# A change to a kernel

A Trainium2 kernel in raw Bass. Each change is traced through the code before it is run; then its result is given, and at the end why.

## The inputs

From the reference program:

~~~python
D_MODEL = 1024
BATCH = 1
SEQ = 512
DEPTH = 1
MEM_LEN = 256
HEAD_DIM = 64
NSA_HEADS = 16
NSA_KV_GROUPS = 4
NSA_HPG = NSA_HEADS // NSA_KV_GROUPS
CMP_LEN = 32
CMP_STRIDE = 16
CMP_HIDDEN = 256
SEL_BLOCK = 64
SEL_TOPK = 8
WINDOW = 512
Q_BLOCK = 128
ROPE_THETA = 500000.0
ROPE_DIM = HEAD_DIM // 4
RNN_WIDTH = D_MODEL
RNN_BLOCKS = 16
RNN_BLOCK_DIM = RNN_WIDTH // RNN_BLOCKS
CONV_WIDTH = 4
RGLRU_C = 8.0
XATTN_HEADS = 4
XATTN_WIDTH = XATTN_HEADS * HEAD_DIM
D_FF = 4 * D_MODEL
N_BRANCHES = 3
RMS_EPS = 1e-6
NSA_Q = NSA_HEADS * HEAD_DIM
NSA_KV = NSA_KV_GROUPS * HEAD_DIM
NSA_GATES = NSA_HEADS * 3
IN_WIDTHS = (NSA_Q, NSA_KV, NSA_KV, NSA_KV, NSA_KV, NSA_KV, NSA_KV, NSA_GATES,
             RNN_WIDTH, RNN_WIDTH, XATTN_WIDTH, N_BRANCHES * D_MODEL)
D_IN = sum(IN_WIDTHS)
DEPTH_2 = 2
SSM_WIDTH = 512
SSM_GROUP = 16
SSM_GROUPS = SSM_WIDTH // SSM_GROUP
SSM_STATE = 64
LOG_DT_MIN = math.log(1e-3)
LOG_DT_MAX = math.log(1e-1)
ATTN_HEADS = 8
D_FF_2 = 2816
def setup_inputs(seed=0):
    out = dict(first_inputs(seed))
    for name, value in second_inputs(seed + 1).items():
        if name != "x":
            out[name + "_2"] = value
    return out
def setup_inputs(seed=0):
    import zlib
    import numpy as np
    out = dict(_drawn_inputs(seed))
    spreads = {}
    factors = {'g_mix': 7.248,
     'cmp_pos_k': 8.0,
     'cmp_pos_v': 28.111,
     'b_rg_a': 8.0,
     'b_rg_i': 8.0,
     'g_mem': 8.0,
     'g_mlp': 2.957,
     'g_final': 2.69,
     'mod_b_2': 2.959,
     'norm_pre_2': 4.381,
     'norm_post_2': 5.799,
     'ssm_a_re_2': 64.0,
     'ssm_a_im_2': 12.371,
     'ssm_log_dt_2': 17.417,
     'ssm_b_re_2': 22.168,
     'ssm_b_im_2': 27.854,
     'ssm_c_re_2': 24.095,
     'ssm_c_im_2': 24.708}
    for name, (base, spread) in spreads.items():
        noise = np.random.default_rng([zlib.crc32(name.encode()), seed]).standard_normal(out[name].shape)
        drawn = base * np.exp(spread * noise) if base else spread * noise
        out[name] = __import__('jax').numpy.asarray(drawn.astype(out[name].dtype))
    for name, factor in factors.items():
        out[name] = (out[name] * factor).astype(out[name].dtype)
    return out
~~~

## The kernel

This version passes the check below. Parts that the changes do not touch are left out, as marked.

~~~python
import itertools
import math
from contextlib import ExitStack
import numpy as np
import concourse.bass as bass
from concourse import mybir
F32 = mybir.dt.float32
F32R = mybir.dt.float32r
BF16 = mybir.dt.bfloat16
ALU = mybir.AluOpType
ACT = mybir.ActivationFunctionType
AX = mybir.AxisListType
NEG = -1e30
EPS = 1e-6
SC = 0.125
# ... lines 16 to 21 left out
    at = 0
# ... lines 23 to 29 left out
NPR = _cols(PR, [("g_mix", 8), ("g_mlp", 8), ("g_final", 8), ("g_mem", 8), ("conv_w", 32), ("conv_b", 8),
                 ("b_a", 8), ("b_i", 8), ("lam", 8), ("mod_b", 144), ("npre", 48), ("npost", 48), ("c", 8),
                 ("fb", 16), ("are", 64), ("aim", 64), ("ldt", 64), ("pos_k", 16), ("pos_v", 16)])
class Done:
    def __init__(self, tag, sem, marks):
        self.tag, self.sem, self.n, self.marks = tag, sem, 0, marks
    def up(self, *names):
        self.n += 1
        for x in names:
            self.marks[x] = (self.tag, self.n)
        return self.sem, 1
# ... lines 41 to 43 left out
    def now(self):
        return self.sem, self.n
# ... lines 46 to 50 left out
        self.m = min(w, 128)
        self.cols = kts * w
SSM_STEPS = [("u", 0)] * 12 + [("h", 0)] + [("f", 0)] * 3 + [
# ... lines 54 to 59 stand in the diff
    S = []
    def add(name, srcs, kts, w, **kw):
        S.append(Stage(name, srcs, kts, w, **kw))
# ... lines 63 to 71 left out
    add("mk", [A["w_mk"]], 8, 256, raw=True, n=256)
# ... lines 73 to 99 left out
    before = None
    for st in S:
        st.b = [b + g for g in range(len(st.srcs))]
        b += len(st.srcs)
        st.o = []
        st.split = []
        st.ahead = []
# ... lines 107 to 112 left out
        st.first = not st.raw and (before is None or before.raw)
        before = st
    for st, nx in zip(S, S[1:] + [None]):
        for g in range(len(st.srcs)):
            more = (st, g + 1) if g + 1 < len(st.srcs) else (nx, 0) if nx is not None and not nx.raw else None
            st.ahead.append(None if st.raw else more)
    return {st.name: st for st in S}, S
def program(nc, A, out, marks_in):
    marks = {}
    ctx = ExitStack()
    with ctx:
        def sb(name, shape, dt=F32):
            return ctx.enter_context(nc.sbuf_tensor(name, shape, dt))
        def sem(name):
            return ctx.enter_context(nc.semaphore(name))
        TE, AC, DV, PO = [Done(x, sem(f"{x}_done"), marks) for x in ("pe", "act", "dve", "pool")]
        dones = {d.tag: d for d in (TE, AC, DV, PO)}
        def at(*name):
            if marks_in is None:
                return TE.sem, 1
            tag, n = marks_in[name]
            return dones[tag].sem, n
        cf = sb("cf", [128, NCF])
        cb_ = sb("cb", [128, NCB], BF16)
        pr = sb("pr", [128, NPR])
        hT = sb("hT", [128, 8, 512])
        XH = sb("XH", [128, 8, 512], F32R)
# ... lines 140 to 150 stand in the diff
        st = sb("st", [128, 80])
        with nc.sbuf_tensor("HH", [128, 8, 512], F32R) as HH, nc.sbuf_tensor("HL", [128, 8, 512], F32R) as HL, \
                nc.sbuf_tensor("YT", [128, 8, 512], F32) as YT:
            pass
        with nc.sbuf_tensor("lower", [128, 4096], F32), nc.sbuf_tensor("GH", [128, 4, 512], F32R) as GH, \
                nc.sbuf_tensor("GL", [128, 4, 512], F32R) as GL:
            pass
        BIG = sb("BIG", [128, 16384])
        banks = [ctx.enter_context(nc.psum_tensor(f"pb{i}", [128, 512], F32)) for i in range(8)]
        w_landed = [sem(f"w_landed{i}") for i in range(3)]
        mod_landed = [sem(f"mod_landed{i}") for i in range(2)]
        const_landed, x_landed, w2_landed, rg_landed, mem_landed, xo_landed = [sem(n) for n in (
# ... lines 163 to 170 stand in the diff
            o, n = CF[name]
            return cf[0:rows, o + a:o + (n if b is None else b)]
        def cbf(name, a=0, b=None, rows=128):
            o, n = CB[name]
            return cb_[0:rows, o + a:o + (n if b is None else b)]
        def p(name, i=0, n=1, rows=128):
            o, _ = PR[name]
            return pr[0:rows, o + i:o + i + n]
        def big(at_, *shape):
            n = math.prod(shape)
            v = BIG[:, at_:at_ + n]
            if len(shape) == 2:
                return v.rearrange("p (a b) -> p a b", a=shape[0])
            return v
        def last_mm(name):
            return at("mm", st_of[name].o[-1][-1])
        qT = big(0, 8, 512)
        ksd = big(4096, 4, 512)
        kwd = big(6144, 4, 512)
        V = big(8192, 4, 512)
        yrnn = big(10240, 8, 512)
        kvd = [big(10240, 4, 512), big(12288, 4, 512)]
        kcT = big(14336 + 256, 124)
        Vc = big(14336 + 384, 4, 64)
        gate = big(14336 + 640, 4, 48)
        hcmp = [big(14336 + 832, 2, 124), big(14336 + 1080, 2, 124)]
        w2s = [big(14336 + 1328, 2, 128), big(14336 + 1584, 2, 64)]
        PcTs = [big(14336 + 832 + 512 * i, 512) for i in range(2)]
        PcS = big(14336 + 1856, 124)
        qx = cf[:, CF["ropeC"][0]:CF["ropeC"][0] + 1024].rearrange("p (a b) -> p a b", a=2)
        XP = [big(4096 + 516 * i, 516) for i in range(2)]
        wrg = big(14336, 2048).rearrange("p (a k n) -> p a k n", a=2, k=8)
        memT = big(6144, 8, 256)
        wxo = big(14336, 4, 512)
        kx = big(5376, 2, 256)
        Vx = big(8192, 2, 256)
        ox = big(8704, 2, 512)
        yx = big(4096, 8, 512)
        ym = yrnn
        csil = cols[:, 0:8]
        sp4, u1, u2, u3, nsp8 = [cols[:, 16 + 8 * i:24 + 8 * i] for i in range(5)]
        def newc(i, n=8):
            return cols[:, 64 + i:64 + i + n]
# ... lines 214 to 228 stand in the diff
        craw = wt
        dmask, ksb, mt2 = mreg[:, 0:512], mreg[:, 512:1024], mreg[:, 1024:2048]
        free0 = CF["ropeC"][0]
        Rr, Ri, Rs = [cf[:, free0 + 288 * i:free0 + 288 * i + 288].rearrange("p (g k) -> p g k", g=32) for i in range(3)]
# ... lines 233 to 238 stand in the diff
            eng.wait_ge(lag_stored, 16 * 8 * (l + 1))
            for x in answer_stored:
                eng.wait_ge(x, 16 * 2 * (l + 1))
        def nsa_unit(n):
# ... lines 243 to 245 left out
            b0 = 64 * (h % 2)
            w = 128 * (i + 1)
            ql = qT[b0:b0 + 64, h // 2, i * 128:(i + 1) * 128]
            br = [(ql, ksd[b0:b0 + 64, g, 0:w], w, True, False, lambda kb: V[:, kb, g * 64:(g + 1) * 64]),
                  (ql, kwd[b0:b0 + 64, g, 0:w], w, True, True, lambda kb: V[:, kb, 256 + g * 64:256 + (g + 1) * 64])]
            return dict(i=i, br=br, b0=b0, dst=ql, gates=gate[:, i, 3 * h + 1:3 * h + 3],
                        extra=(Vc[0:31, g, :], PcTs[n4 % 2][0:31, j * 128:(j + 1) * 128], n4))
        def cross_unit(n):
            h, i = n // 4, n % 4
            b0 = 64 * (h % 2)
# ... lines 256 to 268 stand in the diff
            for d in dones.values():
                if d is not own and (marks_in is None or marks_in[("bar", i, d.tag)][1] > 0):
                    eng.wait_ge(*at("bar", i, d.tag))
# ... lines 272 to 275 left out
        def _(sp):
            sp.dma_start(cf[:, :], A["cf"]).then_inc(const_landed, 16)
            sp.dma_start(BIG[:, 0:NCB], A["cb"]).then_inc(const_landed, 16)
            sp.dma_start(pr[:, :], A["pr"]).then_inc(const_landed, 16)
# ... lines 280 to 309 left out
            for s, g in blocks:
                ahead(s.b[g])
                if s.name == "qx":
# ... lines 313 to 317 left out
                    sp.dma_start(big(14336, 2048), A["w_rg"]).then_inc(rg_landed, 16)
# ... lines 319 to 330 left out
        def _(pe):
# ... lines 332 to 351 left out
            def wide_gemm(s, xh, xl, xw):
                tiles = s.o[0] + s.o[1]
                for t, half in ((0, 0), (1, 0), (0, 1), (1, 1), (2, 1), (3, 1), (2, 0), (3, 0)):
# ... lines 355 to 361 left out
                    for k in range(4):
# ... lines 363 to 365 left out
                        cs, dst, fin = slice(512 * k, 512 * k + 512), banks[o % 2][:, :], not first and k == 3
# ... lines 367 to 380 left out
            def gemm(s, xh, xl=None, xw=None):
# ... lines 382 to 385 left out
                for g, b in enumerate(s.b):
# ... lines 387 to 392 left out
                    for t, o in enumerate(s.o[g]):
                        if o >= 2:
                            pe.wait_ge(*at("ev", o - 2))
                        for k in range(kts):
# ... lines 397 to 399 left out
                            if s.tok:
                                dst, cs = banks[o % 2][:, 0:w], slice(k * w, (k + 1) * w)
# ... lines 402 to 408 left out
                            else:
                                dst, cs = banks[o % 2][0:s.m, 0:n], slice(k * w + t * 128, k * w + t * 128 + s.m)
# ... lines 411 to 423 left out
            def run(s, xh, xl=None, xw=None, after=None):
                for whole in gemm(s, xh, xl, xw):
                    if whole:
                        if after is not None:
                            after()
                        tick()
# ... lines 430 to 459 left out
                                                p_tile(n, j)[:, kb * 128:(kb + 1) * 128], c("ident"))
                    x.then_inc(*TE.up(("turn", kind, n, j)))
            def values(kind, n, u):
                b0 = u["b0"]
# ... lines 464 to 478 left out
            def attend(kind, units, between=None, job=None):
                for n, u in enumerate(units):
                    if between is not None:
                        between(n)
                    scores(kind, n, u)
                    if n >= 2:
                        values(kind, n - 2, units[n - 2])
                    if n >= 1:
                        turn(kind, n - 1, units[n - 1])
                    tick()
                    if job is not None:
                        next(job, None)
                n = len(units)
                values(kind, n - 2, units[n - 2])
                turn(kind, n - 1, units[n - 1])
                values(kind, n - 1, units[n - 1])
# ... lines 495 to 548 left out
            def cmp_scores(n):
# ... lines 550 to 554 left out
                for j in (0, 2, 1, 3):
                    h = 4 * g + j
                    b0 = 64 * (h % 2)
# ... lines 558 to 571 left out
                    x = nc.tensor.transpose(banks[2][0:31, j * 128:(j + 1) * 128], PcS[:, j * 31:(j + 1) * 31], c("ident"))
# ... lines 573 to 588 left out
            def gates(j):
# ... lines 590 to 666 left out
            def ffn(l, f):
# ... lines 668 to 670 left out
                extra = ssm_build(l) if f == 0 else iter(())
# ... lines 672 to 692 left out
            def turn_u(l, ft):
                pe.wait_ge(*at("ev", st_of[("u", l)].o[1][1]))
                if ft > 0:
                    pe.wait_ge(*at("u8", l, ft - 1))
                if ft == 0:
                    pe.wait_ge(perm_landed, 16)
# ... lines 699 to 703 left out
                x.then_inc(*TE.up(("ssm_a", l, ft)))
# ... lines 705 to 732 left out
            def turn_y(l, ft):
                for half in range(2):
                    pe.wait_ge(*at("ty", l, ft, half))
                if ft > 0:
                    pe.wait_ge(*at("gy", l, ft - 1))
# ... lines 738 to 743 stand in the diff
                pre(r)
                jobs = {"u": gemm(st_of[("u", l)], XH, XL, xw(r)), "f": gemm(st_of[("f", l)], XH, XL),
                        "v": gemm(st_of[("mv", l)], XH, XL)}
                for what, ft in SSM_STEPS:
                    if what in jobs:
                        next(jobs[what])
                    elif what == "a":
                        turn_u(l, ft)
                    elif what == "b":
                        drive(l, ft)
                    elif what == "c":
                        answer(l, ft)
                    elif what == "d":
                        turn_y(l, ft)
                tiles = itertools.count()
                def turn_f():
                    tile = next(tiles)
                    if tile == 0:
                        pe.wait_ge(*at("f_in", l))
                        for t in range(4):
                            x = nc.tensor.transpose(banks[4][:, 8 * t:8 * t + 8], tmps[6][0:8, t * 128:(t + 1) * 128],
                                                    c("ident")[0:8, 0:8])
                        x.then_inc(*TE.up(("f_out", l)))
                    if tile == 8:
                        pe.wait_ge(*at("log_f", l))
                        for t in range(4):
# ... lines 770 to 782 stand in the diff
                post(r)
                ffn(l, 1)
        @block.scalar
        def _(act):
# ... lines 787 to 791 left out
            act.wait_ge(*AC.now())
            actf(u1, u1, ACT.Exp, scale=-1.0).then_inc(*AC.up(("lam_exp",)))
            def hi(s, g):
# ... lines 795 to 798 left out
                actf(whl[i % 2][0][:, 0:s.cols], wslots[b % 3][:, 0:s.cols], ACT.Copy).then_inc(*AC.up(("hi", b)))
            def evict(s, fn, ahead=True):
# ... lines 801 to 811 left out
            def run(s, fn):
                for _ in evict(s, fn):
                    pass
# ... lines 815 to 823 left out
            def root(r, n, bank=3, done=None):
                act.wait_ge(*(done or at("sq_mm", r, 7)))
                actf(rcol[:, 0:n // 128], banks[bank][:, 0:n // 128], ACT.Sqrt, bias=c("eps")).then_inc(*AC.up(("root", r)))
                act.wait_ge(*at("spread", r))
                act.wait_ge(*at("rst_old", r))
                actf(rst[:, 0:n], banks[4][:, 0:n], ACT.Copy).then_inc(*AC.up(("rst", r)))
            def high(r, k, x, dst, *free):
                for f in free:
                    act.wait_ge(*f)
                actf(dst[:, k, :], x, ACT.Copy).then_inc(*AC.up(("xh", r, k)))
# ... lines 834 to 838 left out
            def copy_to(dst):
                def fn(j, o, bank):
                    act.wait_ge(*at("mm", o))
                    actf(dst(j), bank[:, 0:dst(j).shape[-1]], ACT.Copy).then_inc(*AC.up(("ev", o)))
# ... lines 843 to 848 left out
            def rope_in(first, scale):
                def fn(j, o, bank):
                    r = first + j
                    act.wait_ge(*at("mm", o))
                    if r >= 2:
                        act.wait_ge(*at("rope_out", r - 2))
                    actf(tmps[2 * (r % 2)][:, :], bank[:, :], ACT.Copy, scale=scale).then_inc(
                        *AC.up(("ev", o), ("rope_in", r)))
# ... lines 857 to 880 left out
            def soft(kind, n, u):
# ... lines 882 to 884 left out
                for j, (ql, kr, w, masked, pad, vf) in enumerate(u["br"]):
# ... lines 886 to 888 left out
                    actf(p_tile(n, j)[:, 0:w], banks[3 + j][:, 0:w], ACT.Exp, bias=base[:, j:j + 1],
                         accum_out=base[:, 4 + j:5 + j]).then_inc(*AC.up(("exp", kind, n, j)))
# ... lines 891 to 902 left out
            def attend(kind, units, between=None, job=None):
                for n, u in enumerate(units):
                    if between is not None:
                        between(n)
                    soft(kind, n, u)
                    if n >= 2:
                        result(kind, n - 2, units[n - 2])
                    if n >= 1:
                        turned(kind, n - 1, units[n - 1])
                    if job is not None:
                        next(job, None)
                n = len(units)
                result(kind, n - 2, units[n - 2])
                turned(kind, n - 1, units[n - 1])
                result(kind, n - 1, units[n - 1])
# ... lines 918 to 1109 left out
            def ffn(l, f, before):
# ... lines 1111 to 1113 left out
                extra = ssm_build(l) if f == 0 else iter(())
# ... lines 1115 to 1137 left out
            for l in range(2):
# ... lines 1139 to 1141 left out
                def u_out(at_, o, bank):
# ... lines 1143 to 1145 left out
                    actf(ut[:, :, at_, :], bank[:, :].rearrange("p (g n) -> p g n", g=32), ACT.Copy).then_inc(*AC.up(("ev", o)))
                def f_out(j, o, bank):
                    act.wait_ge(*at("mm", o))
                    actf(tmps[6][0:8, :], bank[0:8, :], ACT.Copy).then_inc(*AC.up(("ev", o), ("f_in", l)))
                jobs = {"u": evict(st_of[("u", l)], u_out), "f": evict(st_of[("f", l)], f_out),
                        "v": evict(st_of[("mv", l)], copy_to(lambda j: Vt[:, j, :]), ahead=False)}
                for what, ft in SSM_STEPS:
                    if what in jobs:
                        next(jobs[what])
                    elif what == "a":
                        act.wait_ge(*at("ssm_a", l, ft))
                        actf(U8[:, ft, :], banks[2][:, :], ACT.Copy).then_inc(*AC.up(("u8", l, ft)))
# ... lines 1158 to 1161 left out
                    elif what == "c":
                        for half in range(2):
# ... lines 1164 to 1166 left out
                            actf(ty[:, :, 64 * half:64 * half + 64].rearrange("p j (g n) -> p j g n", g=4),
                                 banks[5 + half][0:64, :].rearrange("p (g j n) -> p j g n", g=4, j=8), ACT.Copy).then_inc(
                                *AC.up(("ty", l, ft, half)))
                    elif what == "d":
                        gy = tmps[4 + ft % 2]
                        act.wait_ge(*at("ssm_d", l, ft))
                        if ft >= 2:
                            act.wait_ge(*at("gl", l, "y", ft - 2))
                        actf(gy[:, :].rearrange("p (c j) -> p c j", j=8), banks[7][:, :].rearrange("p (j c) -> p c j", j=8),
                             ACT.Gelu_apprx_tanh).then_inc(*AC.up(("gy", l, ft)))
                        act.wait_ge(*AC.now())
                        actf(GH[:, ft, :], gy[:, :], ACT.Copy).then_inc(*AC.up(("gh", l, "y", ft)))
                def glu_out(at_, o, bank):
                    j = 2 * (at_ // 4) + at_ % 2
                    act.wait_ge(*at("mm", o))
                    if at_ % 4 < 2:
                        if j >= 2:
                            act.wait_ge(*at("glu", l, j - 2))
                        actf(tmps[j % 2][:, :], bank[:, :], ACT.Copy).then_inc(*AC.up(("ev", o)))
                    else:
                        actf(ya[:, j, :], bank[:, :], ACT.Sigmoid).then_inc(*AC.up(("ev", o), ("glu_gate", l, j)))
                tiles = 0
                for whole in evict(st_of[("glu", l)], glu_out, ahead=False):
                    tiles += whole
                    if whole and tiles == 3:
                        act.wait_ge(*at("f_x", l))
# ... lines 1193 to 1215 stand in the diff
                    if at_ >= 4:
                        act.wait_ge(*at("gated2", l, at_ - 4))
                    actf(tmps[at_ % 4][:, :], bank[:, :], ACT.Sigmoid).then_inc(*AC.up(("ev", o), ("mg_gate", l, at_)))
# ... lines 1219 to 1222 left out
                def mo_out(j, o, bank):
                    act.wait_ge(*at("mm", o))
                    actf(Y[:, j, :], bank[:, :], ACT.Copy).then_inc(*AC.up(("ev", o)))
                    y_square(r, j, AC.now())
# ... lines 1227 to 1230 left out
        def _(dve):
            v = nc.vector
            tt, ts, stt = v.tensor_tensor, v.tensor_scalar, v.scalar_tensor_tensor
# ... lines 1234 to 1237 left out
            def own():
                dve.wait_ge(*DV.now())
            def log1p_tail(o, a, b, d):
                ts(b, a, 2.0, None, ALU.add).then_inc(*DV.up())
# ... lines 1242 to 1248 left out
                ts(o, b, 1.0 / 15, 1.0 / 13, ALU.mult, ALU.add).then_inc(*DV.up())
                for i in (11, 9, 7, 5, 3, 1):
# ... lines 1251 to 1253 left out
                    ts(o, d, 1.0 / i, None, ALU.add).then_inc(*DV.up())
# ... lines 1255 to 1257 left out
                ts(o, o, 2.0, None, ALU.mult).then_inc(*DV.up())
# ... lines 1259 to 1261 left out
            ts(u1, p("lam", 0, 8), -1.0, 0.0, ALU.mult, ALU.max).then_inc(*DV.up())
# ... lines 1263 to 1288 left out
            def lo(s, g):
                b, i = s.b[g], s.split[g]
                dve.wait_ge(*at("hi", b))
                h, low = whl[i % 2]
# ... lines 1293 to 1307 left out
            def run(s, fn=None):
                for whole in evict(s, fn):
                    if whole:
                        tick()
# ... lines 1312 to 1335 left out
            def k_out(r):
                rope(r, 512, r % 2, c("ropeS"))
                dst = (ksd, kwd)[r // 2]
# ... lines 1339 to 1395 left out
            def scale(kind, n, u):
# ... lines 1397 to 1417 left out
            def attend(kind, units, between=None, job=None):
                for n, u in enumerate(units):
                    if between is not None:
                        between(n)
                    top(kind, n, u)
                    if n >= 1 and len(u["br"]) > 1:
                        turned(kind, n - 1, units[n - 1])
                    scale(kind, n, u)
                    tick()
                    if job is not None:
                        next(job, None)
                if len(u["br"]) > 1:
                    turned(kind, n, u)
# ... lines 1431 to 1547 left out
            def pre(r):
# ... lines 1549 to 1556 left out
                def low(k):
# ... lines 1558 to 1567 left out
            def post(r, res):
# ... lines 1569 to 1575 left out
                def pair(k):
# ... lines 1577 to 1590 left out
            def ssm_build(l):
# ... lines 1592 to 1703 left out
                X, Z = g32(craw[:, 0:512]), g32(craw[:, 512:1024])
# ... lines 1705 to 1806 left out
            def ffn(l, f):
# ... lines 1808 to 1810 left out
                extra = ssm_build(l) if f == 0 else iter(())
# ... lines 1812 to 1831 left out
            for l in range(2):
# ... lines 1833 to 1838 left out
                for what, ft in SSM_STEPS:
# ... lines 1840 to 1845 left out
                    elif what == "b":
# ... lines 1847 to 1865 left out
                            dve.wait_ge(*at("ssm_zero", l))
                        old = [x.rearrange("p (g c) -> p g c", g=8) for x in (S8[ft % 2], R[0], R[2])]
# ... lines 1868 to 1873 stand in the diff
                       p("fb", 8 * l, 8).unsqueeze(1).to_broadcast([128, 4, 8]), ALU.add).then_inc(*DV.up(("f_x", l)))
                    yield
                    yield
                    dve.wait_ge(*at("f_exp", l))
                    log1p_tail(newc(128, 32), newc(32, 32), newc(64, 32), newc(96, 32))
                    yield
                    stt(out=fx, in0=fx, scalar=0.0, in1=newc(128, 32), op0=ALU.min, op1=ALU.subtract).then_inc(
# ... lines 1881 to 1883 left out
                    dve.wait_ge(*at("f_turn", l))
                    own()
# ... lines 1886 to 1911 stand in the diff
                        j = at_ // 2
                        dve.wait_ge(*at("mg_gate", l, at_))
# ... lines 1914 to 1920 left out
        def _(pool):
            gp = nc.gpsimd
            tt = gp.tensor_tensor
            pool.wait_ge(const_landed, 48)
            def own():
                pool.wait_ge(*PO.now())
            def low(r, k, x, *free):
# ... lines 1928 to 1930 left out
                tt(XL[:, k, :], x, XH[:, k, :].bitcast(F32), ALU.subtract).then_inc(*PO.up(("xl", r, k)))
            def rope_c(r, n, t, C):
# ... lines 1933 to 1935 left out
                tt(tmps[t + 1][:, 0:n], tmps[t][:, 0:n], C, ALU.mult).then_inc(*PO.up(("rope_c", r)))
# ... lines 1937 to 1940 left out
            barrier(PO, pool, "proj")
            rope_c("kc", 124, 0, c("cmpC"))
            barrier(PO, pool, "cmp")
            for n in range(64):
# ... lines 1945 to 1947 left out
                gp.tensor_scalar(p_tile(n, 1)[:, 0:w], p_tile(n, 1)[:, 0:w], st[:, 16 * (n % 4) + 13:16 * (n % 4) + 14], None,
                                 ALU.mult).then_inc(*PO.up(("scaled", "nsa", n, 1)))
            barrier(PO, pool, "nsa")
            for j in range(8):
# ... lines 1952 to 1954 left out
                tt(t2[:, :], t2[:, :], tmps[j % 2][:, :], ALU.mult).then_inc(*PO.up())
                own()
                pool.wait_ge(*at("mult", j))
                tt(t2[:, :], t2[:, :], t1[:, :], ALU.mult).then_inc(*PO.up(("gx", j)))
# ... lines 1959 to 1993 left out
            barrier(PO, pool, "mlp")
            barrier(PO, pool, "final")
            def post(r):
                for k in (0, 2, 4, 6):
                    pool.wait_ge(*at("y_scaled", r, k))
                    tt(hT[:, k, :], hT[:, k, :], Y[:, k, :], ALU.add).then_inc(*PO.up(("h_new", r, k)))
# ... lines 2000 to 2014 left out
            for l in range(2):
# ... lines 2016 to 2020 left out
                for i in range(2):
                    gp.memset(S8[i].rearrange("p (g c) -> p g c", g=8)[:, :, 0:1], 0.0).then_inc(*PO.up(("ssm_zero", l)))
                for ft in range(4):
                    rt = rtab[:, ft, :].rearrange("p (g c) -> p g c", g=8)
                    gp.tensor_copy(rt[:, :, 1:64], r8[:, 8 * ft:8 * ft + 8].unsqueeze(2).to_broadcast([128, 8, 63])).then_inc(
                        *PO.up())
                    gp.memset(rt[:, :, 0:1], 0.0).then_inc(*PO.up())
                own()
                for what, ft in SSM_STEPS:
                    if what == "b":
                        R = [tmps[k][:, :] for k in range(4)]
                        pool.wait_ge(*at("rotated", l, ft, 0))
                        tt(R[0], R[0], R[1], ALU.add).then_inc(*PO.up(("turned", l, ft, 0)))
                        pool.wait_ge(*at("rotated", l, ft, 1))
                        tt(R[2], R[2], R[3], ALU.subtract).then_inc(*PO.up(("turned", l, ft, 1)))
                    elif what == "d":
                        pool.wait_ge(*at("gh", l, "y", ft))
                        tt(GL[:, ft, :], tmps[4 + ft % 2][:, :], GH[:, ft, :].bitcast(F32), ALU.subtract).then_inc(
                            *PO.up(("gl", l, "y", ft)))
# ... lines 2040 to 2053 stand in the diff
                        *PO.up(("gated2", l, 2 * j + 1)))
                    own()
                    pool.wait_ge(*at("gated2", l, 2 * j))
                    tt(mg[:, j, :], ya[:, j, :], yb[:, j, :], ALU.add).then_inc(*PO.up(("mg", l, j)))
                for k in range(8):
                    low(("mg", l), k, mg[:, k, :])
# ... lines 2060 to 2062 left out
            PO.note(("bar", "end", "pool"))
    return marks
def _consts():
# ... lines 2066 to 2069 left out
    put("ident", np.eye(128))
# ... lines 2071 to 2080 left out
        S = np.zeros((128, len(pos)), np.float32)
# ... lines 2082 to 2086 left out
    C, S = rope(np.arange(512))
    put("ropeC", C)
    put("ropeS", S)
    C, S = rope(np.arange(NCMP) * 16 + 31)
# ... lines 2091 to 2123 left out
def _layout(I):
# ... lines 2125 to 2127 left out
    pr = np.zeros((128, NPR), np.float32)
# ... lines 2129 to 2167 left out
    k2 = f("w_cmp_k2")[0].reshape(2, 128, 64).transpose(1, 0, 2)
# ... lines 2169 to 2176 left out
    mk = f("w_mem_kv")[0]
# ... lines 2178 to 2189 left out
    S = lambda fn: np.stack([fn(l) for l in range(2)])
# ... lines 2191 to 2229 left out
~~~

## The check

Each version is built for the chip and then run in the instruction-level simulator with its race detector on. The run must end, and the outputs must be finite and agree with the reference within bounds. A version can fail by a data race, a semaphore race, a deadlock, NaN or inf, wrong values, a read of memory that it has not written, or a refusal by the build. The simulator fills memory that was never written with NaN and refuses most reads of bytes that still belong to an earlier tile.

## Change 1, to the kernel above

~~~diff
--- before.py
+++ after.py
@@ -54,6 +54,8 @@
     ("a", 0), ("a", 1), ("b", 0), ("v", 0), ("v", 0), ("b", 1), ("v", 0), ("a", 2), ("v", 0), ("v", 0), ("c", 0), ("v", 0),
     ("b", 2), ("v", 0), ("d", 0), ("c", 1), ("v", 0), ("a", 3), ("b", 3), ("v", 0), ("d", 1), ("v", 0), ("v", 0), ("c", 2),
     ("d", 2), ("g", 0), ("c", 3), ("v", 0), ("d", 3)]
+FOX_STEPS = [("s", m) for m in range(8)] + [("f", 0)] + [("s", m) for m in range(8, 12)] + [("r", 0)] + [
+    ("s", m) for m in range(12, 16)] + [("f", 1)] + [("t", n) for n in range(5)] + [("r", 1)] + [("t", n) for n in range(5, 18)]
 SSM_LOADS = [("si", 0), ("si", 1), "v", ("so", 0), ("si", 2), ("si", 3), ("so", 1), ("so", 2), ("so", 3)]
 BUILD_A, BUILD_K, BUILD_B, BUILD_T = 16, 33, 34, 45
 def plan(A, ssm_in, ssm_out):
@@ -140,11 +142,16 @@
         XL = sb("XL", [128, 8, 512], F32R)
         wslots = [sb(f"w{i}", [128, 2048]) for i in range(3)]
         whl = [(sb(f"wh{i}", [128, 2048], F32R), sb(f"wl{i}", [128, 2048], F32R)) for i in range(2)]
+        with nc.sbuf_tensor("rows0", [128, 512], F32R) as rows0, nc.sbuf_tensor("rows1", [128, 512], F32R) as rows1, \
+                nc.sbuf_tensor("pick", [128, 8, 128], F32R) as pick:
+            pass
         mreg = sb("mreg", [128, 2304])
         mslots = [mreg[:, 768 * i:768 * i + 768] for i in range(2)]
         macc = mreg[:, 1536:2304]
         modc = [sb(f"modc{i}", [128, 24]) for i in range(6)]
         tmps = [sb(f"tmp{i}", [128, 512]) for i in range(7)]
+        with nc.sbuf_tensor("crow", [128, 512], F32R) as crow:
+            pass
         rst = sb("rst", [128, 512])
         rcol = sb("rcol", [128, 4])
         cols = sb("cols", [128, 400])
@@ -163,8 +170,8 @@
             "const_landed", "x_landed", "w2_landed", "rg_landed", "mem_landed", "xo_landed")]
         zero_stored, drive_stored, lag_stored = [sem(n) for n in ("zero_stored", "drive_stored", "lag_stored")]
         answer_stored = [sem(f"answer_stored{i}") for i in range(2)]
-        perm_landed, ssm_landed, forget_landed, out_landed = [sem(n) for n in (
-            "perm_landed", "ssm_landed", "forget_landed", "out_landed")]
+        perm_landed, ssm_landed, out_landed = [sem(n) for n in (
+            "perm_landed", "ssm_landed", "out_landed")]
         ssm_in, ssm_out = [nc.dram_tensor(n, (2, 4, 128, 2048), F32, kind="Internal").ap() for n in ("ssm_in", "ssm_out")]
         st_of, stages = plan(A, ssm_in, ssm_out)
         def c(name, a=0, b=None, rows=128):
@@ -214,15 +221,14 @@
         Y = YT[:, :, :]
         Vt = big(0, 4, 512)
         rtab = big(2048, 4, 512)
-        qA = big(8192, 8, 512)
-        kA = big(4096, 8, 512)
+        q2 = big(8192, 4, 512)
+        k2 = big(10240, 4, 512)
         U8 = big(8192, 4, 512)
         S8 = [big(10240 + 512 * i, 512) for i in range(2)]
         ty = BIG[0:64, 11264:12288].rearrange("p (j n) -> p j n", j=8)
         cosT, sinT = big(12288, 2048), big(14336, 2048)
         ut = mreg[:, 0:2048].rearrange("p (g t n) -> p g t n", g=32, t=4)
         ya = big(12288, 8, 512)
-        ao = big(2048, 4, 512)
         yb = big(8192, 8, 512)
         mg = big(4096, 8, 512)
         braw, wt, ccat, cx, mt1 = big(12288, 1024), big(13312, 1024), big(14336, 512), big(14848, 512), big(15360, 1024)
@@ -233,6 +239,11 @@
         krp, kip, skr, ski = [cf[:, free0 + 864 + 32 * i:free0 + 896 + 32 * i] for i in range(4)]
         perm = cf[:, free0 + 992:free0 + 1120]
         r8 = newc(176, 32)
+        rows = [rows0, rows1]
+        ncol, sh, lns = newc(32, 32), newc(64, 32), newc(96, 32)
+        nmx, sums = st[:, 0:32], st[:, 32:64]
+        def stat(pr, i, par):
+            return 16 * (pr // 2) + 4 * i + 2 * (pr % 2) + par
         def ssm_stored(eng, l):
             eng.wait_ge(zero_stored, 16 * 7 * (l + 1))
             eng.wait_ge(drive_stored, 16 * 4 * (l + 1))
@@ -256,13 +267,6 @@
             br = [(qx[b0:b0 + 64, h // 2, i * 128:(i + 1) * 128], kx[b0:b0 + 64, h // 2, :], 256, False, False,
                    lambda kb: Vx[:, kb, h * 64:(h + 1) * 64])]
             return dict(i=i, br=br, b0=b0, dst=ox[b0:b0 + 64, h // 2, i * 128:(i + 1) * 128], gates=None, extra=None)
-        def fox_unit(n):
-            i, h = n // 8, n % 8
-            b0 = 64 * (h % 2)
-            w = 128 * (i + 1)
-            br = [(qA[0:66, h, i * 128:(i + 1) * 128], kA[0:66, h, 0:w], w, True, False,
-                   lambda kb: Vt[:, kb, h * 64:(h + 1) * 64])]
-            return dict(i=i, br=br, b0=b0, dst=ao[b0:b0 + 64, h // 2, i * 128:(i + 1) * 128], gates=None, extra=None)
         def barrier(own, eng, i):
             own.note(("bar", i, own.tag))
             eng.wait_ge(*own.now())
@@ -738,6 +742,59 @@
                 for j in range(8):
                     x = nc.tensor.transpose(banks[7][:, j * 64:(j + 1) * 64], ty[:, 7 - j, :], c("ident")[0:64, 0:64])
                 x.then_inc(*TE.up(("ssm_d", l, ft)))
+            def row_scores(l, m):
+                pr, i = m // 4, m % 4
+                w = 128 * (i + 1)
+                if i == 0:
+                    pe.wait_ge(*at("ev", st_of[("mq", l)].o[pr // 2][pr % 2]))
+                    pe.wait_ge(*at("ev", st_of[("mk", l)].o[pr // 2][pr % 2]))
+                if m == 0:
+                    pe.wait_ge(*at("crow", l))
+                    pe.wait_ge(*at("ncol", l))
+                pair = [banks[2 + 2 * (m % 3) + par] for par in range(2)]
+                if m >= 3:
+                    pe.wait_ge(*at("row_sum", l, m - 3, 1))
+                for par in range(2):
+                    mm(pair[par][:, 0:w], q2[64 * par:64 * par + 64, pr, i * 128:(i + 1) * 128],
+                       k2[64 * par:64 * par + 64, pr, 0:w], start=True, stop=False)
+                for par in range(2):
+                    mm(pair[par][:, 0:w], pick[64 * par:64 * par + 40, 2 * pr + par, :], crow[64 * par:64 * par + 40, 0:w],
+                       start=False, stop=False)
+                for par in range(2):
+                    mm(pair[par][:, w - 128:w], cbf("ident"), cbf("causal"), start=False, stop=True).then_inc(
+                        *TE.up(("row_scores", l, m, par)))
+            def turn_rows(l, half):
+                pe.wait_ge(*at("shift", l, half))
+                for i in range(4):
+                    x = nc.tensor.transpose(banks[half][0:4, i * 128:(i + 1) * 128],
+                                            sh[:, 16 * half + 4 * i:16 * half + 4 * i + 4], c("ident"))
+                x.then_inc(*TE.up(("rows_turn", l, half)))
+            def key_scores(l, n):
+                pr, kb = n // 4, n % 4
+                q0 = 128 * kb
+                pair = [banks[2 + 2 * (n % 3) + par] for par in range(2)]
+                if kb == 0 and pr % 2 == 0:
+                    pe.wait_ge(*at("rows_low", l, pr // 2))
+                pe.wait_ge(*(at("weights", l, n - 3, 1) if n >= 3 else at("row_sum", l, (15, 13, 14)[n], 1)))
+                for par in range(2):
+                    mm(pair[par][:, q0:512], k2[64 * par:64 * par + 64, pr, q0:q0 + 128], q2[64 * par:64 * par + 64, pr, q0:512],
+                       start=True, stop=False)
+                for par in range(2):
+                    mm(pair[par][:, q0:512], pick[64 * par:64 * par + 40, 2 * (pr % 2) + par, :],
+                       rows[pr // 2][64 * par:64 * par + 40, q0:512], start=False, stop=False)
+                for par in range(2):
+                    mm(pair[par][:, q0:q0 + 128], cbf("causal"), cbf("ident"), start=False, stop=True).then_inc(
+                        *TE.up(("key_scores", l, n, par)))
+            def key_values(l, n):
+                pr, kb = n // 4, n % 4
+                if kb == 0 and pr >= 2:
+                    pe.wait_ge(*at("gl", l, "a", pr - 2))
+                pe.wait_ge(*at("weights", l, n, 1))
+                for par in range(2):
+                    h = 2 * pr + par
+                    x = mm(banks[pr % 2][64 * par:64 * par + 64, 128 * kb:512], Vt[:, kb, h * 64:h * 64 + 64],
+                           tmps[2 * (n % 2) + par][:, 128 * kb:512], start=kb == 0, stop=kb == 3)
+                x.then_inc(*TE.up(("key_values", l, n)))
             for l in range(2):
                 ffn(l, 0)
                 r = (l, 1)
@@ -770,13 +827,23 @@
                             x = nc.tensor.transpose(banks[3][0:8, t * 128:(t + 1) * 128], newc(8 * t, 8), c("ident"))
                         x.then_inc(*TE.up(("f_turn", l)))
                 run(st_of[("glu", l)], GH, GL, lambda k: at("gl", l, "y", k), turn_f)
-                barrier(TE, pe, ("glu", l))
                 run(st_of[("mq", l)], XH, XL)
+                pe.wait_ge(*at("cum", l))
+                for t in range(4):
+                    x = nc.tensor.transpose(banks[4][:, 8 * t:8 * t + 8], tmps[6][0:8, t * 128:(t + 1) * 128],
+                                            c("ident")[0:8, 0:8])
+                x.then_inc(*TE.up(("cum_turn", l)))
                 run(st_of[("mk", l)], XH, XL)
-                pe.wait_ge(forget_landed, 16 * 16 * (l + 1))
-                barrier(TE, pe, ("qkv", l))
-                attend(("fox", l), [fox_unit(n) for n in range(32)])
-                barrier(TE, pe, ("fox", l))
+                for what, n in FOX_STEPS:
+                    if what == "s":
+                        row_scores(l, n)
+                    elif what == "r":
+                        turn_rows(l, n)
+                    elif what == "t":
+                        if n < 16:
+                            key_scores(l, n)
+                        if 1 <= n < 17:
+                            key_values(l, n - 1)
                 run(st_of[("ao", l)], GH, GL, lambda k: at("gl", l, "a", k))
                 run(st_of[("mg", l)], XH, XL)
                 run(st_of[("mo", l)], XH, XL, xw(("mg", l)))
@@ -1193,23 +1260,52 @@
                         actf(newc(32, 32), newc(0, 32), ACT.Abs).then_inc(*AC.up())
                         act.wait_ge(*AC.now())
                         actf(newc(32, 32), newc(32, 32), ACT.Exp, scale=-1.0).then_inc(*AC.up(("f_exp", l)))
-                barrier(AC, act, ("glu", l))
-                act.wait_ge(*at("aug_ones", l))
-                for h in range(8):
-                    act.dma_start(qA[65:66, h, :], tmps[5][h:h + 1, :]).then_inc(forget_landed, 16)
-                    act.dma_start(kA[64:65, h, :], tmps[6][h:h + 1, :]).then_inc(forget_landed, 16)
-                def half(dst, scale):
+                def copy_scaled(dst, scale):
                     def fn(j, o, bank):
                         act.wait_ge(*at("mm", o))
-                        actf(dst[0:64, 2 * j, :], bank[0:64, :], ACT.Copy, scale=scale).then_inc(*AC.up(("half", o)))
+                        actf(dst[:, j, :], bank[:, :], ACT.Copy, scale=scale).then_inc(*AC.up(("ev", o)))
                     return fn
-                run(st_of[("mq", l)], half(qA, SC))
-                run(st_of[("mk", l)], half(kA, 1.0))
-                barrier(AC, act, ("qkv", l))
-                attend(("fox", l), [fox_unit(n) for n in range(32)])
-                barrier(AC, act, ("fox", l))
-                for k in range(4):
-                    actf(GH[:, k, :], ao[:, k, :], ACT.Copy).then_inc(*AC.up(("gh", l, "a", k)))
+                run(st_of[("mq", l)], copy_scaled(q2, SC))
+                act.wait_ge(*at("cum", l))
+                for par in range(2):
+                    actf(crow[64 * par:64 * par + 8, :], tmps[6][0:8, :], ACT.Copy).then_inc(*AC.up(("crow_high", l, par)))
+                act.wait_ge(*at("cum_turn", l))
+                actf(ncol, banks[4][:, 0:32], ACT.Copy).then_inc(*AC.up(("ncol", l)))
+                run(st_of[("mk", l)], copy_scaled(k2, 1.0))
+                for what, n in FOX_STEPS:
+                    if what == "s":
+                        pr, i = n // 4, n % 4
+                        w = 128 * (i + 1)
+                        for par in range(2):
+                            x = stat(pr, i, par)
+                            act.wait_ge(*at("row_max", l, n, par))
+                            if n > 0:
+                                act.wait_ge(*at("row_sum", l, n - 1, par))
+                            actf(tmps[4 + par][:, 0:w], banks[2 + 2 * (n % 3) + par][:, 0:w], ACT.Exp, bias=nmx[:, x:x + 1],
+                                 accum_out=sums[:, x:x + 1]).then_inc(*AC.up(("row_sum", l, n, par)))
+                    elif what == "f":
+                        act.wait_ge(*AC.now())
+                        actf(lns[:, 16 * n:16 * n + 16], sums[:, 16 * n:16 * n + 16], ACT.Ln).then_inc(*AC.up(("ln", l, n)))
+                    elif what == "r":
+                        act.wait_ge(*at("rows_turn", l, n))
+                        for par in range(2):
+                            actf(rows[n][64 * par:64 * par + 4, :], banks[n][0:4, :], ACT.Copy).then_inc(
+                                *AC.up(("rows_high", l, n, par)))
+                    elif what == "t":
+                        if n < 16:
+                            pr, kb = n // 4, n % 4
+                            q0 = 128 * kb
+                            for par in range(2):
+                                act.wait_ge(*at("key_scores", l, n, par))
+                                if n >= 2:
+                                    act.wait_ge(*at("key_values", l, n - 2))
+                                x = 8 * kb + 2 * pr + par
+                                actf(tmps[2 * (n % 2) + par][:, q0:512], banks[2 + 2 * (n % 3) + par][:, q0:512], ACT.Exp,
+                                     bias=ncol[:, x:x + 1]).then_inc(*AC.up(("weights", l, n, par)))
+                        if n >= 5 and n % 4 == 1:
+                            pr = n // 4 - 1
+                            act.wait_ge(*at("key_values", l, 4 * pr + 3))
+                            actf(GH[:, pr, :], banks[pr % 2][:, :], ACT.Copy).then_inc(*AC.up(("gh", l, "a", pr)))
                 run(st_of[("ao", l)], copy_to(lambda j: yb[:, j, :]))
                 def mg_out(at_, o, bank):
                     act.wait_ge(*at("mm", o))
@@ -1868,6 +1964,14 @@
                         tt(old[0][:, :, 1:64], old[1][:, :, 0:63], old[2][:, :, 0:63], ALU.subtract).then_inc(
                             *DV.up(("ssm_s", l, ft)))
                 def forget_steps():
+                    dve.wait_ge(*at("ssm_a", l, 3))
+                    for low in (0, 64):
+                        tt(pick[low:low + 40, :, :], c("ident")[low:low + 40, low:low + 8].unsqueeze(2).to_broadcast([40, 8, 128]),
+                           c("ident")[low:low + 40, low + 32:low + 40].unsqueeze(2).to_broadcast([40, 8, 128]), ALU.add).then_inc(
+                            *DV.up())
+                    for x in (rows0, rows1, crow):
+                        ts(x[0:104, :].rearrange("p (a b) -> p a b", a=4), c("ident")[0:104, :].unsqueeze(1).to_broadcast(
+                            [104, 4, 128]), 0.0, None, ALU.mult).then_inc(*DV.up(("rows_zero", l)))
                     yield
                     dve.wait_ge(*at("f_out", l))
                     tt(fx.rearrange("p (a b) -> p a b", a=4), banks[4][:, 0:32].rearrange("p (a b) -> p a b", a=4),
@@ -1886,26 +1990,42 @@
                     v.tensor_tensor_scan(tmps[5][0:8, :], c("one", rows=8).to_broadcast([8, 512]), banks[3][0:8, :], 0.0,
                                          ALU.mult, ALU.add).then_inc(*DV.up())
                     own()
-                    ts(tmps[6][0:8, :], tmps[5][0:8, :], -1.0, None, ALU.mult).then_inc(*DV.up())
+                    ts(tmps[6][0:8, :], tmps[5][0:8, :], -1.0, None, ALU.mult).then_inc(*DV.up(("cum", l)))
                     yield
                 steps = forget_steps()
                 for whole in evict(st_of[("glu", l)], None, ahead=False):
                     if whole:
                         next(steps, None)
-                barrier(DV, dve, ("glu", l))
-                def half(dst, scale):
-                    def fn(j, o, bank):
-                        dve.wait_ge(*at("half", o))
-                        ts(dst[0:64, 2 * j + 1, :], bank[64:128, :], scale, None, ALU.mult).then_inc(*DV.up(("ev", o)))
-                    return fn
-                run(st_of[("mq", l)], half(qA, SC))
-                run(st_of[("mk", l)], half(kA, 1.0))
-                barrier(DV, dve, ("qkv", l))
-                attend(("fox", l), [fox_unit(n) for n in range(32)])
-                barrier(DV, dve, ("fox", l))
-                for k in (0, 2):
-                    dve.wait_ge(*at("gh", l, "a", k))
-                    tt(GL[:, k, :], ao[:, k, :], GH[:, k, :].bitcast(F32), ALU.subtract).then_inc(*DV.up(("gl", l, "a", k)))
+                run(st_of[("mq", l)])
+                dve.wait_ge(*at("crow_high", l, 1))
+                for par in range(2):
+                    tt(crow[64 * par + 32:64 * par + 40, :], tmps[6][0:8, :], crow[0:8, :].bitcast(F32),
+                       ALU.subtract).then_inc(*DV.up(("crow", l)))
+                run(st_of[("mk", l)])
+                for what, n in FOX_STEPS:
+                    if what == "s":
+                        pr, i = n // 4, n % 4
+                        w = 128 * (i + 1)
+                        for par in range(2):
+                            x = stat(pr, i, par)
+                            dve.wait_ge(*at("row_scores", l, n, par))
+                            v.tensor_reduce(nmx[:, x:x + 1], banks[2 + 2 * (n % 3) + par][:, 0:w], AX.X, ALU.max,
+                                            negate=True).then_inc(*DV.up(("row_max", l, n, par)))
+                    elif what == "f":
+                        dve.wait_ge(*at("ln", l, n))
+                        own()
+                        tt(sh[:, 16 * n:16 * n + 16], nmx[:, 16 * n:16 * n + 16], lns[:, 16 * n:16 * n + 16],
+                           ALU.subtract).then_inc(*DV.up(("shift", l, n)))
+                    elif what == "r":
+                        dve.wait_ge(*at("rows_high", l, n, 1))
+                        for par in range(2):
+                            tt(rows[n][64 * par + 32:64 * par + 36, :], banks[n][0:4, :], rows[n][0:4, :].bitcast(F32),
+                               ALU.subtract).then_inc(*DV.up(("rows_low", l, n)))
+                    elif what == "t" and n >= 5 and n % 4 == 1:
+                        pr = n // 4 - 1
+                        dve.wait_ge(*at("gh", l, "a", pr))
+                        tt(GL[:, pr, :], banks[pr % 2][:, :], GH[:, pr, :].bitcast(F32), ALU.subtract).then_inc(
+                            *DV.up(("gl", l, "a", pr)))
                 run(st_of[("ao", l)])
                 def mg_out(at_, o, bank):
                     if at_ % 2 == 0:
@@ -2040,14 +2160,6 @@
                 for j in range(8):
                     pool.wait_ge(*at("glu_gate", l, j))
                     tt(ya[:, j, :], ya[:, j, :], tmps[j % 2][:, :], ALU.mult).then_inc(*PO.up(("glu", l, j)))
-                barrier(PO, pool, ("glu", l))
-                gp.memset(qA[64:66, :, :], 1.0).then_inc(*PO.up())
-                gp.memset(kA[64:66, :, :], 1.0).then_inc(*PO.up(("aug_ones", l)))
-                barrier(PO, pool, ("qkv", l))
-                barrier(PO, pool, ("fox", l))
-                for k in (1, 3):
-                    pool.wait_ge(*at("gh", l, "a", k))
-                    tt(GL[:, k, :], ao[:, k, :], GH[:, k, :].bitcast(F32), ALU.subtract).then_inc(*PO.up(("gl", l, "a", k)))
                 for j in range(8):
                     pool.wait_ge(*at("mg_gate", l, 2 * j + 1))
                     tt(yb[:, j, :], yb[:, j, :], tmps[(2 * j + 1) % 4][:, :], ALU.mult).then_inc(
~~~

### Trace

1. Hunks in order.
 - `FOX_STEPS`: a new schedule of "s", "f", "r", "t" steps.
 - Allocations: `rows0`, `rows1`, `pick` are opened and closed before `mreg`, and `crow` before `rst`.
 - Semaphores: `forget_landed` goes.
 - Views: `qA`, `kA`, `ao` go; `q2` (8192..10240), `k2` (10240..12288), `ncol`, `sh`, `lns`, `nmx`, `sums` and `stat` come. `fox_unit` goes.
 - PE: `row_scores` and `key_scores` on banks 2 to 7, `turn_rows` on banks 0 and 1, `key_values` on banks 0 and 1, the `cum_turn` transposes on bank 4. Barriers `glu`, `qkv`, `fox` go.
 - ACT: `copy_scaled`, `crow` high part, `ncol`, exponentials, `Ln`, `rows` high part, weights, `GH`.
 - DVE: fills of `pick`, `rows` and `crow`, `("cum", l)`, row maxima, shifts, low parts, `GL`.
 - Pool: barriers, ones and its share of `GL` go.

2. Does the aliasing cost space or overlap live data? `rows0`+`rows1`+`pick` is 2048+2048+4096 = 8192 bytes, and `mreg` that reuses the place is 9216. `crow` and `rst` are both 2048 bytes. No growth. `ut` is `mreg[:, 0:2048]`, the same bytes as all three. Its last readers are the `turn_u` matmuls, and the fill starts with `dve.wait_ge(*at("ssm_a", l, 3))`. That closes the earlier side. The next writes to `mreg` are in lines left out.

3. Is the arithmetic right? `tmps[6]` is minus the cumulative sum, so `crow` adds -c_k to each row. `nmx` is -max, `sh = nmx - lns` is -logsumexp, and the second pass computes exp(s + sh_q + ncol_k). c_q cancels. `ncol` index `8 * kb + 2 * pr + par` matches the transpose into columns `8 * t` plus head. `stat` gives rows `2*(pr%2)+par` within a half, matching `pick` index `2 * (pr % 2) + par`. Causal: `ident.T @ causal` in the first pass, `causal.T @ ident` in the second, which is the transposed mask. Values are sound.

4. Is `pick` right and written? Partition `low+h` and `low+32+h` get 1 in block h. Both ident operands start at `low`, one quadrant, as the Trainium skill's Vector page wants. The rows 8..31 of `crow` and 4..31 of `rows` are zeroed by the `ts` over partitions 0..103. The low-part writes at 32 and 96 take inputs from partition 0. `banks[n][0:4, :]` is the only PSUM input of its instruction. Operands are legal.

5. Banks 2 to 7, first pass. m=0: banks 2, 3; m=1: 4, 5; m=2: 6, 7; m=3 waits `row_sum(0,1)`; m=15 is back on 2, 3. m=0 waits `ncol`, which is the read of bank 4. Second pass: n=0 on 2, 3 waits row_sum 15; n=1 on 4, 5 waits 13; n=2 on 6, 7 waits 14; these residues mod 3 are 0, 1, 2. n=3 waits weights 0. Closed by the tuple `(15, 13, 14)[n]`.

6. Accumulation. `start=kb == 0` covers columns 0..511 of 64 partitions; kb=1..3 add to `128*kb:512`. The PSUM page says the clear goes by bank and quadrants; par 0 has partitions 0..63, par 1 has 64..127, separate quadrants. Each group is sound.

7. Bank 0 as a transposing buffer. `turn_rows(0)` writes `banks[0][0:4, ...]`. It waits `shift(0)`, which follows `ln(0)` on ACT, itself after all evictions of `mk`. Readers are ACT `rows_high(0)` and DVE `rows_low(0)`. The next writer is `key_values(0)`, after `key_scores(0)`, where pr=0, kb=0 gives `pe.wait_ge(*at("rows_low", l, 0))`. Closed.

8. Bank 1 the same way. Order in `FOX_STEPS`: t0..t4, r1, t5. PE at r1 writes `banks[1][0:4, ...]` and raises `rows_turn(1)`. At t5 it runs `key_scores(5)`: pr=1, kb=1, so no wait on `rows_low`; it waits `weights(2, 1)`. Then `key_values(4)`: pr=1, kb=0, destination `banks[pr % 2]` = bank 1, `start=True`, columns 0..511. Its waits: `if kb == 0 and pr >= 2` is false, leaving `pe.wait_ge(*at("weights", l, 4, 1))`.

9. Does `weights(4, 1)` imply that bank 1 has been read? On ACT, t4 comes before r1: `weights(4,0)`, `weights(4,1)`, then `act.wait_ge(*at("rows_turn", l, 1))` and the two copies from `banks[1][0:4, :]`. So that value is reached before either copy begins. DVE then waits `rows_high(1, 1)` and subtracts twice from `banks[1][0:4, :]`. PE first waits `rows_low(l, 1)` in `key_scores(8)`, at t8, after it has issued key_values 4, 5 and 6 into bank 1.

10. Could another wait order it? Between r1 and `key_values(4)` PE has only the waits on weights 2 and 4, both earlier in ACT's queue than the copies. DVE contributes none. After `rows_turn(1)` two ACT copies of 512 columns and two DVE subtractions stand against one `key_scores(5)`. The accesses are unordered: PE writes partitions 0..63 of bank 1 while ACT or DVE reads partitions 0..3 of it. The PSUM page makes the same bank and quadrant a collision as well, and the low parts could be formed from attention sums.

11. Removed Pool barrier `("glu", l)`. Pool's last products read `tmps[0]` and `tmps[1]` for j = 6, 7. ACT's `weights(0, par)` writes those tiles with a wait on `key_scores(0, par)` only. No printed wait on `("glu", l, 6)` or `("glu", l, 7)` remains before it; a wait in the left-out lines could exist. In time the distance is large, since the whole first pass lies between. This is a second, weaker suspicion of the same class.

12. Remaining places. `tmps[2 * (n % 2) + par]` is rewritten at n+2 after `key_values(n)`: closed by `act.wait_ge(*at("key_values", l, n - 2))`. Key values of pr=2 reuse bank 0 after `gl("a", 0)`, issued by DVE at t5, while PE needs it at t9: no cycle. pr=3 waits `gl("a", 1)`, produced at t9, needed at t13: no cycle. `rst` is written again only in `root`, after later work that depends on `key_values`. `yb` overwrites `q2` and `k2` after the `ao` matmuls, behind PE's reads.

13. Weighing: no build fault or wait cycle is seen, and the numbers agree. The fault met first is in layer 0 at t5, the write of bank 1 by `key_values(4)` against the reads for `rows_high(1)` and `rows_low(1)`, missing on every schedule. A race detector should report it before any output is compared.

Verdict before the run: it fails with a data race (chance of passing: 5 in 100).

### Result

The version failed with a data race.

~~~text
RaceCondition: Single-core race (core 0)
WRITE(tmp0) without proper synchronization with prior op READ(tmp0) which is Pool instruction #271, but this WRITE is only synchronized with Pool instructions through #270.
Prior Instruction I-28451 :  PL TensorTensor wait:S[act_done]>=937 out=[dt.float32@BIG_set+15360:[[16384, 128], [1, 512]]] in=[dt.float32@BIG_set+15360:[[16384, 128], [1, 512]], dt.float32@tmp0_set:[[512, 128], [1, 512]]] op=AluOpType.mult  update:S[pool_done]++1
Current Instruction I-20753 : ACT Activation wait:S[pe_done]>=842 out=[dt.float32@tmp0_set:[[512, 128], [1, 512]]] in=[dt.float32@pb2_set:[[512, 128], [1, 512]], dt.float32@cols_set+96:[[400, 128], [1, 1]], 1, 0] func=ActivationFunctionType.Exp  update:S[act_done]++1
~~~

## Trying a fix

Step 11 found this fault: Pool #271, writing `BIG` at 15360 (`ya[:, 6, :]`), is `("glu", l, 6)` reading `tmp0`; `weights(0, 0)` writes it, ordered only through #270. Steps 8 to 10 hold for bank 1. Likely the same slip: `ao` enters banks 0 and 1 without `gl("a", 3)`.

~~~diff
--- before.py
+++ after.py
@@ -788,4 +788,6 @@
             def key_values(l, n):
                 pr, kb = n // 4, n % 4
+                if kb == 0 and pr == 1:
+                    pe.wait_ge(*at("rows_low", l, 1))
                 if kb == 0 and pr >= 2:
                     pe.wait_ge(*at("gl", l, "a", pr - 2))
@@ -845,4 +847,5 @@
                         if 1 <= n < 17:
                             key_values(l, n - 1)
+                pe.wait_ge(*at("gl", l, "a", 3))
                 run(st_of[("ao", l)], GH, GL, lambda k: at("gl", l, "a", k))
                 run(st_of[("mg", l)], XH, XL)
@@ -1273,4 +1276,5 @@
                 actf(ncol, banks[4][:, 0:32], ACT.Copy).then_inc(*AC.up(("ncol", l)))
                 run(st_of[("mk", l)], copy_scaled(k2, 1.0))
+                act.wait_ge(*at("glu", l, 7))
                 for what, n in FOX_STEPS:
                     if what == "s":
~~~

`("glu", l, 7)` orders Pool's reads of `tmps[0]` and `tmps[1]` before the weights. `rows_low(1)` comes after both ACT copies and both subtractions, and `gl("a", 3)` after the last reads of banks 0 and 1. Every awaited event depends only on earlier PE work, so no cycle arises, and no count or space changes. The remaining risk is a reuse in left-out lines, such as `mreg`, or a numerical fault that the early stop hid. Chance of passing: 76 in 100.

The patched version passed the check.

The run confirms that nothing else fails once the three waits stand; no run tested the waits for `rows_low` and for `gl("a", 3)` alone, and the patched version was not run on a chip. The `ao` wait guesses at left-out lines. The patch cures the fault. ACT now waits for `("glu", l, 7)` before its whole row pass, where only the weights need it, and `ao` cannot start on `GL[:, 0, :]` while later parts are formed.

## Why change 1 failed

The deciding rule, that a write needs a semaphore order after another engine's read, stands in the message and in the Trainium skill's overview (engines synchronise only through semaphores). In the kernel before the change the `("glu", l)` barriers, which ACT and Pool both joined after these products, covered j=6 and j=7.

On a chip nothing orders the pair, but Pool would have to lag through `mq`, `mk` and the whole row pass; harm there is not run.

The trace in hindsight. The decisive cause differs from the one the trace put first: step 13 ranked bank 1 first, while step 11 held the reported pair as a "second, weaker suspicion". False is step 13, "The fault met first is in layer 0 at t5": the message names the write of `tmp0` at t0. Step 11 hedged on left-out lines; the message settles that no wait there covers #271. The bank 1 race of steps 8 to 10 follows from the code, yet the stop at t0 leaves it not run. The patched version does not have it: `key_values` waits `rows_low` of half 1 at n=4. Step 12 follows banks 0 and 1 up to pr=3 and does not ask what orders the `ao` matmuls behind the last reads of them.

To carry over. When barriers are removed, list every scratch tile and bank that another engine was still reading or writing before the barrier, and find for each later access that conflicts with it a wait, or a chain of waits, that reaches the earlier access, however far apart in time they lie.
